# A change to a kernel

A Trainium2 kernel in raw Bass. Each change is traced through the code before it is run; then its result is given, and at the end why.

## The inputs

From the reference program:

~~~python
D_MODEL = 1024
BATCH = 1
SEQ = 128
DEPTH = 2
DEC_BATCH = 1
DEC_SEQ = 128
PAST_LEN = 128
GRID_W = 64
N_MIXERS = 2
EPS = 1e-6
D_RNN = 1280
LRU_BLOCKS = 16
LRU_BLOCK = D_RNN // LRU_BLOCKS
CONV_W = 4
CONV_LEFT = 2
LRU_C = 8.0
N_HEADS = 8
HEAD_DIM = 64
V_DIM = 2 * HEAD_DIM
QK_W = N_HEADS * 2 * HEAD_DIM
ROPE_PAIRS = HEAD_DIM // 4
ROPE_THETA = 10000.0
Q_BLOCK = 128
N_EXPERTS = 64
N_GROUPS = 8
TOPK_GROUPS = 4
TOP_K = 8
D_EXPERT = 256
D_SHARED = 256
ROUTED_SCALE = 2.5
kernel_name = 'hybrid_rglru_diffattn_moe_diffusion_step'
_drawn_inputs = setup_inputs
def setup_inputs(seed: int = 0) -> dict:
    key = jax.random.key(seed)
    ks = jax.random.split(key, 32)
    n_lru = (DEPTH + N_MIXERS - 1) // N_MIXERS
    n_attn = DEPTH // N_MIXERS
    D = D_MODEL
    def nrm(k, shape, scale):
        return jax.random.normal(k, shape, jnp.float32) * scale
    u = jax.random.uniform(ks[15], (n_lru, 2, D_RNN), jnp.float32, 0.9, 0.999)
    return {
        'x_prompt': nrm(ks[0], (BATCH, SEQ, D), 1.0),
        'x_sample': nrm(ks[1], (DEC_BATCH, DEC_SEQ, D), 1.0),
        'c': nrm(ks[2], (DEC_BATCH, D), 1.0),
        'state_lru': nrm(ks[3], (DEC_BATCH, n_lru, 2, D_RNN), 0.5),
        'cache_k': nrm(ks[4], (DEC_BATCH, n_attn, PAST_LEN, N_HEADS, 2 * HEAD_DIM), 1.0),
        'cache_v': nrm(ks[5], (DEC_BATCH, n_attn, PAST_LEN, N_HEADS, V_DIM), 1.0),
        'c_ctx': nrm(ks[6], (D,), 1.0),
        'mod_w': nrm(ks[7], (DEPTH, D, 6 * D), 0.5 * D ** -0.5),
        'mod_b': nrm(ks[8], (DEPTH, 6 * D), 0.02),
        'norm_g': 1.0 + nrm(ks[9], (DEPTH, 4, D), 0.05),
        'lru_w_in': nrm(ks[10], (n_lru, D, 2 * D_RNN), D ** -0.5),
        'lru_conv_w': nrm(ks[11], (n_lru, CONV_W, D_RNN), CONV_W ** -0.5),
        'lru_conv_b': nrm(ks[12], (n_lru, D_RNN), 0.02),
        'lru_gate_w': nrm(ks[13], (n_lru, 2, 2, LRU_BLOCKS, LRU_BLOCK, LRU_BLOCK), LRU_BLOCK ** -0.5),
        'lru_gate_b': nrm(ks[14], (n_lru, 2, 2, D_RNN), 0.1),
        'lru_lambda': jnp.log(u) - jnp.log1p(-u),
        'lru_w_out': nrm(ks[16], (n_lru, D_RNN, D), D_RNN ** -0.5),
        'attn_w_qkv': nrm(ks[17], (n_attn, D, 3 * QK_W), D ** -0.5),
        'attn_lambda': nrm(ks[18], (n_attn, 4, HEAD_DIM), 0.1),
        'attn_subln': 1.0 + nrm(ks[19], (n_attn, V_DIM), 0.05),
        'attn_w_o': nrm(ks[20], (n_attn, N_HEADS * V_DIM, D), (N_HEADS * V_DIM) ** -0.5),
        'moe_router': nrm(ks[21], (DEPTH, D, N_EXPERTS), D ** -0.5),
        'moe_router_bias': nrm(ks[22], (DEPTH, N_EXPERTS), 0.01),
        'moe_w_gate': nrm(ks[23], (DEPTH, N_EXPERTS, D, D_EXPERT), D ** -0.5),
        'moe_w_up': nrm(ks[24], (DEPTH, N_EXPERTS, D, D_EXPERT), D ** -0.5),
        'moe_w_down': nrm(ks[25], (DEPTH, N_EXPERTS, D_EXPERT, D), D_EXPERT ** -0.5),
        'shared_w_gate': nrm(ks[26], (DEPTH, D, D_SHARED), D ** -0.5),
        'shared_w_up': nrm(ks[27], (DEPTH, D, D_SHARED), D ** -0.5),
        'shared_w_down': nrm(ks[28], (DEPTH, D_SHARED, D), D_SHARED ** -0.5),
    }
def setup_inputs(seed=0):
    import zlib
    import numpy as np
    out = dict(_drawn_inputs(seed))
    spreads = {}
    factors = {}
    for name, (base, spread) in spreads.items():
        noise = np.random.default_rng([zlib.crc32(name.encode()), seed]).standard_normal(out[name].shape)
        drawn = base * np.exp(spread * noise) if base else spread * noise
        out[name] = __import__('jax').numpy.asarray(drawn.astype(out[name].dtype))
    for name, factor in factors.items():
        out[name] = (out[name] * factor).astype(out[name].dtype)
    return out
~~~

## The kernel

This version passes the check below. Parts that the changes do not touch are left out, as marked.

~~~python
import math
from collections import namedtuple
from contextlib import ExitStack
import numpy as np
import concourse.bass as bass
from concourse import mybir
F32 = mybir.dt.float32
I32 = mybir.dt.int32
U32 = mybir.dt.uint32
BF16 = mybir.dt.bfloat16
ALU = mybir.AluOpType
ACT = mybir.ActivationFunctionType
AX = mybir.AxisListType.X
P = 128
NS = 2
T = NS * P
D = 1024
KD = D // P
R = 1280
KR = R // P
BLK = 80
HALF = 640
H = 8
HD = 64
E = 64
NG = 8
TOPG = 4
# ... lines 28 to 35 stand in the diff
LAM0 = 0.8 - 0.6 * math.exp(-0.3)
SCALE = HD ** -0.5
RING = 4
SLOT = 6144
# ... lines 40 to 45 left out
N_EXPERT = (36, 112)
# ... lines 47 to 49 left out
G_START = [0, 0, 128, 256, 384]
G_END = [256, 384, 512, 640, 640]
G_OFF = [0, 256, 640, 1024, 1408]
G_HALF = 1664
GATE_BANKS = (0, 1, 2, 3, 7)
XM_BANKS = (5, 6, 2, 3)
G_INPUTS = [[k for k in range(5) if G_START[k] <= c * P < G_END[k]] for c in range(5)]
# ... lines 57 to 63 stand in the diff
    c[:, C_TRI:C_TRI + P] = np.triu(np.ones((P, P)))
    c[:, C_ONE:C_ONE + P] = 1.0
    c[:, C_IOTA:C_IOTA + 64] = np.arange(64)
    c[:, C_E] = np.arange(P)
    c[:, C_EPS] = EPS
# ... lines 69 to 74 stand in the diff
    ar = (t // 64).astype(np.float32)[:, None] * freqs
    ac = (t % 64).astype(np.float32)[:, None] * freqs
# ... lines 77 to 79 left out
SEMAPHORES = """
# ... lines 81 to 86 left out
win_done gelu_ready xr_ready xc_ready gate_summed gates_ready tanh_exp_done q_ready m_ready
# ... lines 88 to 95 stand in the diff
""".split()
PAIR_SEMAPHORES = """
# ... lines 98 to 103 stand in the diff
        self.eng, self.sem, self.n = eng, sem, 0
    def keep(self, ins):
        ins.then_inc(self.sem, 1)
        self.n += 1
    def settle(self):
        self.eng.wait_ge(self.sem, self.n)
def slot_value(n):
    expert = [e for n0 in N_EXPERT for e in range(n0, n0 + E)]
    silent = N_LEFT_OUT + tuple(range(N_GATE, N_GATE + RING))
    return sum(0 if m in silent else 32 if m in expert else 48 for m in range(n % RING, n + 1, RING))
def trunk(nc, a, outs):
    y_prompt, y_sample, new_state, new_k, new_v = outs
    ctx = ExitStack()
    with ctx:
        def sb(name, shape, dt=F32):
            return ctx.enter_context(nc.sbuf_tensor(name, shape, dt))
        sem = {name: ctx.enter_context(nc.semaphore(name)) for name in SEMAPHORES}
        s = namedtuple("Signals", SEMAPHORES)(**sem)
        extra = [namedtuple("Extra", ["loaded"] + PAIR_SEMAPHORES)(
            *[sem[f"x{L}_{n}"] for n in ["loaded"] + PAIR_SEMAPHORES]) for L in (0, 1)]
        ring = sb("ring", [P, RING, SLOT])
        con = sb("con", [P, C_N])
# ... lines 126 to 141 left out
        PS = ctx.enter_context(nc.psum_tensor("PS", [P, 8, 512], F32))
        ident, tri, ones = con[:, C_ID:C_ID + P], con[:, C_TRI:C_TRI + P], con[:, C_ONE:C_ONE + P]
        iota, ecol, epsc = con[:, C_IOTA:C_IOTA + 64], con[:, C_E:C_E + 1], con[:, C_EPS:C_EPS + 1]
# ... lines 145 to 176 left out
        xg, hE, hT2 = c(KD, P), c(F), c(2, P)
        c(D // 2)
# ... lines 179 to 194 stand in the diff
        shared_w = c(SLOT)
        oparts = [shared_w[:, q * (D // 2):(q + 1) * (D // 2)].bitcast(BF16) for q in range(3)]
# ... lines 197 to 203 stand in the diff
        qT, kT = c(H, NS, P), c(H, 3, P)
# ... lines 205 to 238 left out
        for st, dst in ((0, 2), (None, 0), (1, 1)):
# ... lines 240 to 244 left out
        def slot(n):
            return ring[:, n % RING]
        def loaded(eng, n):
# ... lines 248 to 256 left out
        def mod_copied(eng, m):
            if m in MOD_DVE:
                eng.wait_ge(s.mod_dve, MOD_DVE.index(m) + 1)
            if m in MOD_ACT:
                eng.wait_ge(s.mod_act, MOD_ACT.index(m) + 1)
# ... lines 262 to 268 left out
        def bc(ap, axis, n):
            v = ap.unsqueeze(axis)
            shape = list(v.shape)
            shape[axis] = n
# ... lines 273 to 278 stand in the diff
                with eng.If(count > 2):
                    with eng.Fori(1, XITEMS // 2) as i:
# ... lines 281 to 287 left out
        block = ctx.enter_context(nc.Block())
        @block.sync
        def _(eng):
            def load_rows(n, src, k, width):
                v = ring_view(n, k, width)
                done = sem[f"slot{n % RING}_loaded"]
# ... lines 294 to 296 left out
                else:
                    cut = {8: (0, 3, 6, 8), 5: (0, 2, 4, 5)}[k]
# ... lines 299 to 301 left out
            def load_gate_up(place, gate, up, done):
                v = place[:, 0:4096].rearrange("p (m n) -> p m n", m=2)
                for i, w in enumerate((gate, up)):
                    eng.dma_start(v[:, i, :], w.rearrange("(p k) f -> p (k f)", p=P)).then_inc(done, 16)
            def load_down(place, down, done):
                eng.dma_start(place[:, 4096:6144], down.rearrange("(p c) n -> p (c n)", p=P)).then_inc(done, 16)
            def load_shared(gate, up, down, done):
                v = shared_w[:, 0:4096].rearrange("p (k m f) -> p k m f", k=KD, m=2)
                for i, w in enumerate((gate, up)):
                    eng.dma_start(v[:, :, i, :], w.rearrange("(k p) f -> p k f", p=P)).then_inc(done, 16)
                eng.dma_start(shared_w[:, 4096:6144].rearrange("p (c n) -> p c n", c=2),
                              down.rearrange("(c p) n -> p c n", p=P)).then_inc(done, 16)
            def slot_sem(n):
                return sem[f"slot{n % RING}_loaded"]
            def moe_loads(L, free_router, free_shared, free_first):
# ... lines 317 to 320 left out
                for e in (3, 1, 0, 2) if L == 0 else (3, 0, 1, 2):
# ... lines 322 to 346 stand in the diff
            def load_mod(m):
# ... lines 348 to 352 left out
            for n in range(1, N_GATE):
                if n > RING:
                    eng.wait_ge(*used(n - RING))
# ... lines 356 to 361 left out
            for j in range(4):
# ... lines 363 to 365 left out
                src = a["lru_gate_w"][0, d, g].rearrange("(h b) i j -> b i h j", h=2)
                for b in range(8):
                    r = b * BLK
                    while r < (b + 1) * BLK:
                        k = r // P
                        end = min((k + 1) * P, (b + 1) * BLK)
                        col = G_OFF[k] + b * BLK - G_START[k]
                        eng.dma_start(store[r - k * P:end - k * P, :, col:col + BLK],
                                      src[b, r - b * BLK:end - b * BLK]).then_inc(sem[f"gate{j}_loaded"], 16)
# ... lines 375 to 388 left out
            for j in (2, 3, 0, 1, 4, 5):
# ... lines 390 to 396 stand in the diff
                          [:, :, j * 512:(j + 1) * 512], KD, 512)
# ... lines 398 to 412 left out
        def _(eng):
# ... lines 414 to 435 left out
        def _(eng):
            def mm(out, lhsT, rhs, first, last):
                return eng.matmul(out, lhsT, rhs, start=first, stop=last, skip_group_check=True)
# ... lines 439 to 550 left out
            def gather(sg_, j, Sb):
                eng.wait_ge(sg_.s_ready, j + 1)
                for half in range(2):
                    for i in range(4):
                        k = half * 4 + i
                        for part in range(3):
                            for st in range(NS):
                                ins = mm(PS[:, 6 + half, i * P:(i + 1) * P],
                                         parts[part][:, st * D + k * P:st * D + (k + 1) * P], Sb[:, st, :],
                                         part + st == 0, part + st == 3)
                    ins.then_inc(sg_.gathered, 1)
# ... lines 562 to 574 stand in the diff
                for fc in range(2):
                    ins = eng.transpose(PS[:, 7, fc * P:(fc + 1) * P], hE[:, fc * P:(fc + 1) * P], ident)
# ... lines 577 to 601 stand in the diff
                        ins = mm(PS[:, 2 * st + half, :], wT[buf][:, st * P:(st + 1) * P],
# ... lines 603 to 612 stand in the diff
                w = ring_view(N_ROUTER[L], KD, E)
                for k in range(KD):
# ... lines 615 to 631 left out
                for fc in range(2):
# ... lines 633 to 637 left out
                    if fc == 0:
                        eng.wait_ge(s.router_copied, L + 1)
                        eng.wait_ge(s.xm_dve, 2 * L + 1)
                        eng.wait_ge(s.mask_ready, L + 1)
                        mm(PS[:, 4, 0:E], tri, mask[:, 0, :], True, True)
                        mm(PS[:, 4, E:2 * E], ones, mask[:, 0, :], True, False)
# ... lines 644 to 672 stand in the diff
                    for half in range(2):
                        for fc in range(2):
# ... lines 675 to 713 stand in the diff
                mm(PS[:, 7, 0:64], ident, ones[:, 0:64], True, True).then_inc(s.y_done, 1)
# ... lines 715 to 802 left out
        def _(eng):
# ... lines 804 to 901 left out
            def copy_gathered(sg_, j):
                eng.wait_ge(sg_.gathered, 2 * j + 1)
                eng.copy(xg[:, 0:4, :].rearrange("p k n -> p (k n)"), PS[:, 6, :]).then_inc(sg_.xg_act, 1)
# ... lines 905 to 910 left out
            def moe(L):
# ... lines 912 to 928 left out
                eng.copy(parts[1], x32).then_inc(s.xm_act, 1)
# ... lines 930 to 954 stand in the diff
                    copy_hidden(xs, i)
                    copy_down(xs, i)
# ... lines 957 to 1014 left out
        def _(eng):
# ... lines 1016 to 1149 left out
            for d in range(2):
                eng.wait_ge(s.ix_ready, d + 1)
                for c in range(KR):
# ... lines 1153 to 1156 left out
                    for st in range(NS):
                        cut = slice(st * P, (st + 1) * P)
# ... lines 1159 to 1163 left out
                    if d:
# ... lines 1165 to 1167 left out
                        eng.tensor_tensor(gel[:, c, :], gel[:, c, :], HF[:, c, :], ALU.mult).then_inc(s.yT_ready, 1)
# ... lines 1169 to 1177 left out
            for n in range(4):
                L, q = divmod(n, 2)
                dve.keep(eng.tensor_tensor(gg[:, n], modT[:, L, 24 * q + 16:24 * q + 24],
                                           bc(gvec(L, 2 * q + 1), 2, NS), ALU.mult))
            dve.settle()
# ... lines 1183 to 1213 stand in the diff
            def rest_of_down(sg_, j):
# ... lines 1215 to 1219 left out
            def lowest_of_down(sg_, j):
                eng.wait_ge(sg_.o_act, 3 * j + 3)
                eng.tensor_tensor(oparts[2], orest, oparts[1], ALU.subtract).then_inc(sg_.o_dve, 1)
# ... lines 1223 to 1271 left out
            def moe(L):
# ... lines 1273 to 1280 left out
                def shared_hidden(fc):
# ... lines 1282 to 1342 stand in the diff
                        rest_of_down(s, j)
# ... lines 1344 to 1357 stand in the diff
                    rest_of_down(xs, i)
# ... lines 1359 to 1362 left out
            def rope_in_place(w):
                src = qkv[:, w, 1].rearrange("p (h a b j) -> p h a b j", h=2 * H, a=2, b=2)
# ... lines 1365 to 1370 left out
                src = qkv[:, w, 1].rearrange("p (h d) -> p h d", h=2 * H)
                dve.keep(eng.tensor_tensor(src, src, bc(con[:, C_COS:C_COS + HD], 1, 2 * H), ALU.mult))
                dve.settle()
                eng.tensor_tensor(qkv[:, w, 1], qkv[:, w, 1], rope[:, w], ALU.add).then_inc(s.roped, 1)
# ... lines 1375 to 1460 left out
~~~

## The check

Each version is built for the chip and then run in the instruction-level simulator with its race detector on. The run must end, and the outputs must be finite and agree with the reference within bounds. A version can fail by a data race, a semaphore race, a deadlock, NaN or inf, wrong values, a read of memory that it has not written, or a refusal by the build. The simulator fills memory that was never written with NaN and refuses most reads of bytes that still belong to an earlier tile.

## Change 1, to the kernel above

~~~diff
--- before.py
+++ after.py
@@ -28,8 +28,29 @@
 F = 256
 SLOTS = 64
 XITEMS = T * 8 // SLOTS
-ITEMS = E + XITEMS
-PAIRS = E // 2
+STATIC = 4
+BODY = "BABABABD"
+ROUNDS = 3
+PASSES = 2 + ROUNDS * len(BODY)
+COLS = 4 * PASSES
+ITEMS = COLS + 2 * XITEMS
+SUBS = {"A": (0, 0, 1, 1), "B": (0, 0, 1, 2), "D": (0, 0, 0, 1)}
+FIRST = [sum(SUBS[q][-1] + 1 for q in BODY[:i]) for i in range(len(BODY))]
+PER_ROUND = sum(SUBS[q][-1] + 1 for q in BODY)
+def column_ranks():
+    big, mid = iter(range(STATIC, STATIC + ROUNDS)), iter(range(STATIC + ROUNDS, E))
+    lanes = [[(0, 2), (1, 2)], [(2, 2), (3, 2)]]
+    n_mid = ROUNDS * (BODY.count("B") + 2 * BODY.count("A"))
+    small = iter(range(STATIC + ROUNDS + n_mid, E))
+    for _ in range(ROUNDS):
+        for kind in BODY:
+            if kind == "A":
+                lanes.append([(next(mid), 2), (next(mid), 2)])
+            elif kind == "B":
+                lanes.append([(next(mid), 2), (next(small), 1), (next(small), 1)])
+            else:
+                lanes.append([(next(big), 3), (next(small), 1)])
+    return [(rank, block) for places in lanes for rank, blocks in places for block in range(blocks)]
 EPS = 1e-6
 ROUTED = 2.5
 BIG = 3.0e38
@@ -57,7 +78,11 @@
 C_ID, C_TRI, C_ONE, C_IOTA, C_E, C_EPS, C_COS, C_SIN = 0, 128, 256, 384, 448, 449, 450, 514
 C_SEL = 578
 C_FOLD = 580
-C_N = 644
+C_RANK = 644
+C_PLACE = C_RANK + COLS
+C_KEY = C_PLACE + COLS
+C_STEP = C_KEY + 1
+C_N = C_STEP + 4
 def constants():
     c = np.zeros((P, C_N), np.float32)
     c[:, C_ID:C_ID + P] = np.eye(P)
@@ -69,6 +94,11 @@
     c[:, C_FOLD:C_FOLD + E] = np.tile(np.eye(E), (2, 1))
     for stream in range(NS):
         c[stream::32, C_SEL + stream] = 1.0
+    for i, (rank, block) in enumerate(column_ranks()):
+        c[:, C_RANK + i], c[:, C_PLACE + i] = rank, -1.0 - 32 * block
+    c[:, C_KEY] = E - 1 - np.arange(P)
+    c[0:STATIC, C_KEY] = 1e5 * (STATIC - np.arange(STATIC))
+    c[:, C_STEP:C_STEP + 4] = SLOTS * np.arange(4)
     pairs = HD // 4
     freqs = (10000.0 ** (-np.arange(pairs, dtype=np.float32) / pairs)).astype(np.float32)
     t = np.arange(P)
@@ -88,8 +118,8 @@
 ix_ready u_ready exps_done decay_ready yT_ready wout_half mixer_done
 state_ready state_turned state_copied state_stored rms_out x_new
 logits_done scores_ready xm_turned xm_dve xm_act xm_pool sh_summed sh_silu sh_h router_summed router_copied
-mask_ready ranks_done pos_ready nb_ready hi_done m_cols_ready ppT_turned ppT_ready
-xtable_done xtable_ready
+mask_ready ranks_done pos_ready plan_dve plan_pe ids_ready ppT_turned ppT_ready
+xtable_ready
 lam_ready qkv_summed qkv_act qkv_dve roped qk_turned qkT_act qkT_dve
 sc_done nm_ready p_ready w_ready wt_turned wt_ready pv_done o_copied o_squared o_rms o_normed oT_turned
 oT_act oT_dve wo_done kv_stored outputs_stored y_done
@@ -98,6 +128,8 @@
 s_ready gathered xg_act xg_dve gu_done silu_ready h_ready h_turned hT_ready down_done
 o_act o_dve wT_turned wT_ready scattered
 """.split()
+PLAN_DVE = {"keys_ready": 1, "cols_ready": 2, "nb_ready": 3, "m_cols_ready": 4}
+PLAN_PE = {"keys_spread": 1, "ids_done": 2, "hi_done": 3, "table_done": 4, "extra_done": 5}
 SEMAPHORES += PAIR_SEMAPHORES + [f"x{L}_{n}" for L in (0, 1) for n in ["loaded"] + PAIR_SEMAPHORES]
 class Steps:
     def __init__(self, eng, sem):
@@ -179,16 +211,18 @@
         S = [c(P).bitcast(BF16).rearrange("p (s n) -> p s n", s=NS) for _ in range(2)]
         wT = [c(P).bitcast(BF16) for _ in range(2)]
         wslot = c(8)
-        posI, com3 = c(ITEMS, NS), c(3 * ITEMS * NS // 2).bitcast(BF16).rearrange("p (s e q) -> p s e q", s=NS, q=3)
-        com_rest = c(NS, E)
+        posL, com3 = c(ITEMS, NS), c(3 * ITEMS * NS // 2).bitcast(BF16).rearrange("p (s e q) -> p s e q", s=NS, q=3)
+        com_rest = c(NS, COLS)
         shg, shh = c(2, T), c(2, T)
         scores, sel, masked, rep, mask, comb, pp = (c(NS, E) for _ in range(7))
         gtop = c(NS, NG, 8)
         gsc, gm8, idxf, gmask = c(NS, NG), c(NS, 8), c(NS, 8), c(NS, NG)
         eq = c(NS, NG, TOPG)
         wsum = c(NS, 2)
-        nb = c(1, 8)
-        M, bM = c(32), c(32)
+        nb = c(1, 16)
+        M, Mx, bM = c(COLS), c(XITEMS), c(XITEMS)
+        key, above = c(E), c(E)
+        xtab_place = c(COLS + XITEMS + 8)
         ppT, combT = c(T), c(T)
         sg = c(F)
         logitsT = sg
@@ -197,7 +231,8 @@
         orest = shared_w[:, 3 * (D // 2):3 * (D // 2) + D]
         ident16 = sb("ident16", [P, P // 2])[:, :].bitcast(BF16)
         idx = sb("idx", [P, NS, 8], U32)
-        xtab = sb("xtab", [1, 64], I32)
+        xtab = xtab_place.bitcast(I32)
+        X_IDS, X_COUNT = COLS, COLS + XITEMS
         c = Carve()
         qkv = c(3, NS, D)
         kv_c = c(2, D)
@@ -273,6 +308,12 @@
             return v.to_broadcast(shape)
         def ring_view(n, k, width):
             return slot(n)[:, 0:k * width].rearrange("p (k n) -> p k n", k=k)
+        ID_COL = [4 * i + SUBS[kind].index(q) for i, kind in enumerate(BODY) for q in range(SUBS[kind][-1] + 1)]
+        FREED = [(0, 1), (2, 3)] + [[m + RING for m in range(FIRST[i], FIRST[i] + SUBS[kind][-1] + 1)
+                                     if m + RING < PER_ROUND] for i, kind in enumerate(BODY[:-1])]
+        def lanes(kind, first):
+            cut = {"A": (0, 64, 128), "B": (0, 64, 96, 128), "D": (0, 64, 96, 128)}[kind]
+            return [(lo, hi - lo, (first + SUBS[kind][lo // 32]) % RING) for lo, hi in zip(cut, cut[1:])]
         def extra_pairs(eng, count, body):
             with eng.If(count > 0):
                 body(0)
@@ -322,25 +363,29 @@
                     eng.wait_ge(*free_first[e])
                     load_gate_up(ring[:, e], a["moe_w_gate"][L, e], a["moe_w_up"][L, e], slot_sem(e))
                     load_down(ring[:, e], a["moe_w_down"][L, e], sem[f"down{e}_loaded"])
-                with eng.Fori(1, E // RING) as it:
-                    for i in range(2):
-                        eng.wait_ge(s.gu_done, it * 2 + (L * PAIRS + i - 1))
-                        for q in (2 * i, 2 * i + 1):
-                            load_gate_up(ring[:, q], a["moe_w_gate"][L, it * RING + q], a["moe_w_up"][L, it * RING + q],
-                                         slot_sem(q))
-                        eng.wait_ge(s.down_done, it * 4 + 2 * (L * PAIRS + i - 1))
-                        for q in (2 * i, 2 * i + 1):
-                            load_down(ring[:, q], a["moe_w_down"][L, it * RING + q], sem[f"down{q}_loaded"])
+                eng.wait_ge(s.ids_ready, L + 1)
+                with eng.Fori(0, ROUNDS) as it:
+                    for p, taken in enumerate(FREED):
+                        done = it * len(BODY) + (L * PASSES + p + 1)
+                        experts = [eng.value_load(xtab[0:1, bass.ds(it * 4 * len(BODY) + (2 * 4 + ID_COL[m]), 1)],
+                                                  min_val=0, max_val=E - 1) for m in taken]
+                        eng.wait_ge(s.gu_done, done)
+                        for m, e in zip(taken, experts):
+                            load_gate_up(ring[:, m % RING], a["moe_w_gate"][L, e], a["moe_w_up"][L, e],
+                                         slot_sem(m % RING))
+                        eng.wait_ge(s.down_done, it * 2 * len(BODY) + 2 * (L * PASSES + p + 1))
+                        for m, e in zip(taken, experts):
+                            load_down(ring[:, m % RING], a["moe_w_down"][L, e], sem[f"down{m % RING}_loaded"])
             def extra_loads(L):
                 xs = extra[L]
-                eng.wait_ge(s.down_done, 2 * ((L + 1) * PAIRS - 1))
+                eng.wait_ge(s.down_done, 2 * (L + 1) * PASSES)
                 eng.wait_ge(s.xtable_ready, L + 1)
-                count = eng.value_load(xtab[0:1, 32:33], min_val=0, max_val=XITEMS)
+                count = eng.value_load(xtab[0:1, X_COUNT:X_COUNT + 1], min_val=0, max_val=XITEMS)
                 def load_pair(i):
                     if not isinstance(i, int):
                         eng.wait_ge(xs.down_done, i * 2)
                     for q in range(2):
-                        e = eng.value_load(xtab[0:1, bass.ds(i * 2 + q, 1)], min_val=0, max_val=E - 1)
+                        e = eng.value_load(xtab[0:1, bass.ds(i * 2 + (X_IDS + q), 1)], min_val=0, max_val=E - 1)
                         load_gate_up(ring[:, q], a["moe_w_gate"][L, e], a["moe_w_up"][L, e], xs.loaded)
                         load_down(ring[:, q], a["moe_w_down"][L, e], xs.loaded)
                 extra_pairs(eng, count, load_pair)
@@ -390,7 +435,7 @@
                 if j < 2:
                     eng.wait_ge(s.y_done, 1)
                 elif j < 4:
-                    eng.wait_ge(s.down_done, 2 * PAIRS)
+                    eng.wait_ge(s.down_done, 2 * PASSES)
                 else:
                     eng.wait_ge(s.qkv_summed, 2 * (j - 3))
                 load_rows(N_QKV + j, a["attn_w_qkv"][0].rearrange("(k p) n -> p k n", p=P)
@@ -562,13 +607,12 @@
             def gate_up(sg_, j, places, wait_loaded):
                 eng.wait_ge(sg_.xg_act, j + 1)
                 eng.wait_ge(sg_.xg_dve, j + 1)
-                wait_loaded(0)
-                wait_loaded(1)
+                wait_loaded()
                 for k in range(KD):
-                    for e in range(2):
-                        w = ring[:, places[e], 0:4096].rearrange("p (m k f) -> p k m f", m=2, k=KD)
-                        ins = mm(PS[e * 64:(e + 1) * 64, 6, :].rearrange("p (m f) -> p m f", m=2),
-                                 xg[:, k, e * 64:(e + 1) * 64], w[:, k], k == 0, k == KD - 1)
+                    for lo, n, q in places:
+                        w = ring[:, q, 0:4096].rearrange("p (m k f) -> p k m f", m=2, k=KD)
+                        ins = mm(PS[lo:lo + n, 6, :].rearrange("p (m f) -> p m f", m=2),
+                                 xg[:, k, lo:lo + n], w[:, k], k == 0, k == KD - 1)
                 ins.then_inc(sg_.gu_done, 1)
             def turn_hidden(sg_, j):
                 eng.wait_ge(sg_.h_ready, j + 1)
@@ -577,25 +621,24 @@
                 ins.then_inc(sg_.h_turned, 1)
             def down(sg_, j, places, wait_loaded):
                 eng.wait_ge(sg_.hT_ready, j + 1)
-                wait_loaded(0)
-                wait_loaded(1)
+                wait_loaded()
                 for half in range(2):
                     for fc in range(2):
-                        for e in range(2):
+                        for lo, n, q in places:
                             at = 4096 + fc * D + half * 512
-                            ins = mm(PS[e * 64:(e + 1) * 64, 4 + half, :], hT2[:, fc, e * 64:(e + 1) * 64],
-                                     ring[:, places[e], at:at + 512], fc == 0, fc == 1)
+                            ins = mm(PS[lo:lo + n, 4 + half, :], hT2[:, fc, lo:lo + n],
+                                     ring[:, q, at:at + 512], fc == 0, fc == 1)
                     ins.then_inc(sg_.down_done, 1)
             def turn_slots(sg_, item, j, buf):
                 eng.wait_ge(sg_.s_ready, j + 1)
                 eng.wait_ge(sg_.xg_dve, j + 1)
                 for st in range(NS):
                     mm(PS[:, 7, 256 + st * P:256 + (st + 1) * P], S[buf][:, st, :], ident16, st == 0, True)
-                    ins = mm(PS[:, 7, 0:6], S[buf][:, st, :],
-                             com3[:, st, bass.ds(item, 2), :].rearrange("p e q -> p (e q)"), False, st == 1)
+                    ins = mm(PS[:, 7, 0:12], S[buf][:, st, :],
+                             com3[:, st, bass.ds(item, 4), :].rearrange("p e q -> p (e q)"), False, st == 1)
                 ins.then_inc(sg_.wT_turned, 1)
             def scatter(sg_, j, st, buf):
-                eng.wait_ge(sg_.wT_ready, 3 * j + 1)
+                eng.wait_ge(sg_.wT_ready, 5 * j + 1)
                 for part in range(3):
                     eng.wait_ge((sg_.o_act, sg_.o_act, sg_.o_dve)[part], 3 * j + (2, 3, 3)[part])
                     for half in range(2):
@@ -603,10 +646,16 @@
                                  oparts[part][:, half * 512:(half + 1) * 512], False, False)
                 ins.then_inc(sg_.scattered, 1)
             def moe(L):
-                def static_gate_up(it, i):
-                    places = (2 * i, 2 * i + 1)
-                    gate_up(s, L * PAIRS + it * 2 + i, places, lambda e: eng.wait_ge(
-                        sem[f"slot{places[e]}_loaded"], it * 32 + slot_value(N_EXPERT[L] + places[e])))
+                def pass_gate_up(j, places, turn):
+                    def wait_loaded():
+                        for q, times in turn:
+                            eng.wait_ge(sem[f"slot{q}_loaded"], times * 32 + slot_value(N_EXPERT[L] + q))
+                    gate_up(s, j, places, wait_loaded)
+                def pass_down(j, places, turn):
+                    def wait_loaded():
+                        for q, times in turn:
+                            eng.wait_ge(sem[f"down{q}_loaded"], times * 16 + (L * 256 + 16))
+                    down(s, j, places, wait_loaded)
                 n = 2 * L + 1
                 norm_in(n)
                 loaded(eng, N_ROUTER[L])
@@ -644,29 +693,39 @@
                         mm(PS[:, 4, E:2 * E], tri, mask[:, 1, :], False, True)
                         mm(PS[0:E, 5, 0:1], mask[:, 0, :], ones[:, 0:1], True, False)
                         mm(PS[0:E, 5, 0:1], mask[:, 1, :], ones[:, 0:1], False, True).then_inc(s.ranks_done, 1)
-                eng.wait_ge(s.nb_ready, L + 1)
-                mm(PS[0:E, 5, 8:9], tri[0:E, 0:E], nb[0:E, 0, 4:5], True, True)
-                mm(PS[0:1, 5, 16:17], nb[0:E, 0, 4:5], ones[0:E, 0:1], True, True).then_inc(s.hi_done, 1)
                 eng.wait_ge(s.xm_act, 4 * (L + 1))
                 eng.wait_ge(s.xm_pool, 2 * (L + 1))
-                gather(s, L * PAIRS, S[0])
+                gather(s, L * PASSES, S[0])
+                eng.wait_ge(s.plan_dve, PLAN_DVE["keys_ready"] + 4 * L)
+                mm(PS[0:E, 5, 64:128], ones[0:E, 0:E], key[0:E, :], True, True).then_inc(s.plan_pe, 1)
                 eng.wait_ge(s.pos_ready, L + 1)
                 for st in range(NS):
                     eng.transpose(PS[0:E, 4, st * P:(st + 1) * P], pp[:, st, :], ident)
                     ins = eng.transpose(PS[0:E, 4, 256 + st * P:256 + (st + 1) * P], comb[:, st, :], ident)
                 ins.then_inc(s.ppT_turned, 1)
-                turn_slots(s, 0, L * PAIRS, 0)
-                static_gate_up(0, 0)
+                turn_slots(s, 0, L * PASSES, 0)
+                eng.wait_ge(s.plan_dve, PLAN_DVE["cols_ready"] + 4 * L)
+                mm(PS[0:1, 5, 128:128 + COLS], ecol[0:E, :], M[0:E, :], True, True).then_inc(s.plan_pe, 1)
+                pass_gate_up(L * PASSES, lanes("A", 0), [(0, 0), (1, 0)])
+                eng.wait_ge(s.plan_dve, PLAN_DVE["nb_ready"] + 4 * L)
+                mm(PS[0:E, 5, 8:9], tri[0:E, 0:E], nb[0:E, 0, 4:5], True, True)
+                mm(PS[0:1, 5, 16:17], nb[0:E, 0, 4:5], ones[0:E, 0:1], True, True).then_inc(s.plan_pe, 1)
                 sum_ggb(n, (2, 3, 2, 3))
-                eng.wait_ge(s.m_cols_ready, L + 1)
                 eng.wait_ge(s.ppT_ready, L + 1)
-                mm(PS[0:1, 5, 128:160], ecol[0:E, :], M[0:E, :], True, True)
-                for st in range(NS):
-                    mm(PS[:, 5, st * 32:(st + 1) * 32], ppT[0:E, st * P:(st + 1) * P], M[0:E, :], True, False)
-                    mm(PS[:, 5, st * 32:(st + 1) * 32], ones[0:E, :], bM[0:E, :], False, True)
-                    ins = mm(PS[:, 5, 64 + st * 32:64 + (st + 1) * 32], combT[0:E, st * P:(st + 1) * P],
+                for st in range(NS):
+                    at = st * 2 * COLS
+                    mm(PS[:, 4, at:at + COLS], ppT[0:E, st * P:(st + 1) * P], M[0:E, :], True, True)
+                    ins = mm(PS[:, 4, at + COLS:at + 2 * COLS], combT[0:E, st * P:(st + 1) * P],
                              M[0:E, :], True, True)
-                ins.then_inc(s.xtable_done, 1)
+                ins.then_inc(s.plan_pe, 1)
+                eng.wait_ge(s.plan_dve, PLAN_DVE["m_cols_ready"] + 4 * L)
+                mm(PS[0:1, 5, 256:288], ecol[0:E, :], Mx[0:E, :], True, True)
+                for st in range(NS):
+                    at = 288 + st * 64
+                    mm(PS[:, 5, at:at + 32], ppT[0:E, st * P:(st + 1) * P], Mx[0:E, :], True, False)
+                    mm(PS[:, 5, at:at + 32], ones[0:E, :], bM[0:E, :], False, True)
+                    ins = mm(PS[:, 5, at + 32:at + 64], combT[0:E, st * P:(st + 1) * P], Mx[0:E, :], True, True)
+                ins.then_inc(s.plan_pe, 1)
                 eng.wait_ge(s.sh_h, 2 * (L + 1))
                 w = shared_w[:, 4096:6144].rearrange("p (c n) -> p c n", c=2)
                 for st in range(NS):
@@ -675,39 +734,39 @@
                             ins = mm(PS[:, 2 * st + half, :], shh[:, fc, st * P:(st + 1) * P],
                                      w[:, fc, half * 512:(half + 1) * 512], fc == 0, False)
                 eng.wait_ge(s.xtable_ready, L + 1)
-                def group(it, first, last):
-                    for i in range(2):
-                        j = L * PAIRS + it * 2 + i
-                        places = (2 * i, 2 * i + 1)
-                        more = not (last and i == 1)
-                        if not (first and i == 0):
-                            static_gate_up(it, i)
-                        if not (first and i == 0):
-                            scatter(s, j - 1, 0, (i + 1) % 2)
-                        turn_hidden(s, j)
-                        if not (first and i == 0):
-                            scatter(s, j - 1, 1, (i + 1) % 2)
-                        if more:
-                            eng.wait_ge(s.hT_ready, j + 1)
-                            gather(s, j + 1, S[(i + 1) % 2])
-                        down(s, j, places, lambda e: eng.wait_ge(
-                            sem[f"down{places[e]}_loaded"], it * 16 + (L * 256 + 16)))
-                        if more:
-                            turn_slots(s, it * 4 + 2 * i + 2, j + 1, (i + 1) % 2)
-                group(0, True, False)
-                with eng.Fori(1, PAIRS // 2 - 1) as it:
-                    group(it, False, False)
-                group(PAIRS // 2 - 1, False, True)
-                for st in range(NS):
-                    scatter(s, (L + 1) * PAIRS - 1, st, 1)
+                def one_pass(j, i, places, turn, item, first=False, more=True):
+                    if not first:
+                        pass_gate_up(j, places, turn)
+                        for st in range(NS):
+                            scatter(s, j - 1, st, (i + 1) % 2)
+                    turn_hidden(s, j)
+                    if more:
+                        eng.wait_ge(s.hT_ready, j + 1)
+                        gather(s, j + 1, S[(i + 1) % 2])
+                    pass_down(j, places, turn)
+                    if more:
+                        turn_slots(s, item + 4, j + 1, (i + 1) % 2)
+                def one_round(it, last):
+                    for i, kind in enumerate(BODY):
+                        used_ = range(FIRST[i], FIRST[i] + SUBS[kind][-1] + 1)
+                        one_pass(it * len(BODY) + (L * PASSES + 2 + i), i, lanes(kind, FIRST[i]),
+                                 [(m % RING, it * (PER_ROUND // RING) + (1 + m // RING)) for m in used_],
+                                 it * 4 * len(BODY) + 4 * (2 + i), more=not (last and i == len(BODY) - 1))
+                for i in range(2):
+                    one_pass(L * PASSES + i, i, lanes("A", 2 * i), [(2 * i, 0), (2 * i + 1, 0)], 4 * i, first=i == 0)
+                with eng.Fori(0, ROUNDS - 1) as it:
+                    one_round(it, False)
+                one_round(ROUNDS - 1, True)
+                for st in range(NS):
+                    scatter(s, (L + 1) * PASSES - 1, st, 1)
                 xs = extra[L]
-                count = eng.value_load(xtab[0:1, 32:33], min_val=0, max_val=XITEMS)
+                count = eng.value_load(xtab[0:1, X_COUNT:X_COUNT + 1], min_val=0, max_val=XITEMS)
                 def extra_pair(i):
                     gather(xs, i, S[0])
-                    turn_slots(xs, i * 2 + E, i, 0)
-                    gate_up(xs, i, (0, 1), lambda e: eng.wait_ge(xs.loaded, i * 96 + 96))
+                    turn_slots(xs, i * 4 + COLS, i, 0)
+                    gate_up(xs, i, lanes("A", 0), lambda: eng.wait_ge(xs.loaded, i * 96 + 96))
                     turn_hidden(xs, i)
-                    down(xs, i, (0, 1), lambda e: None)
+                    down(xs, i, lanes("A", 0), lambda: None)
                     for st in range(NS):
                         scatter(xs, i, st, 0)
                 extra_pairs(eng, count, extra_pair)
@@ -930,25 +989,25 @@
                 for fc in range(2):
                     eng.wait_ge(s.sh_summed, 2 * L + fc + 1)
                     eng.activation(shg[:, fc, :], PS[:, fc, 0:T], ACT.Silu).then_inc(s.sh_silu, 1)
-                copy_gathered(s, L * PAIRS)
+                copy_gathered(s, L * PASSES)
                 eng.wait_ge(s.ppT_turned, L + 1)
                 act.keep(eng.copy(ppT[0:E, :], PS[0:E, 4, 0:T]))
                 eng.copy(combT[0:E, :], PS[0:E, 4, T:2 * T]).then_inc(s.ppT_ready, 1)
                 copy_ggb(n, (2, 3, 2, 3))
                 def group(it, last):
                     for i in range(2):
-                        j = L * PAIRS + it * 2 + i
+                        j = L * PASSES + it * 2 + i
                         silu(s, j)
                         copy_hidden(s, j)
                         if not (last and i == 1):
                             copy_gathered(s, j + 1)
                         copy_down(s, j)
-                with eng.Fori(0, PAIRS // 2 - 1) as it:
+                with eng.Fori(0, PASSES // 2 - 1) as it:
                     group(it, False)
-                group(PAIRS // 2 - 1, True)
+                group(PASSES // 2 - 1, True)
                 xs = extra[L]
                 eng.wait_ge(s.xtable_ready, L + 1)
-                count = eng.value_load(xtab[0:1, 32:33], min_val=0, max_val=XITEMS)
+                count = eng.value_load(xtab[0:1, X_COUNT:X_COUNT + 1], min_val=0, max_val=XITEMS)
                 def extra_pair(i):
                     copy_gathered(xs, i)
                     silu(xs, i)
@@ -1183,31 +1242,31 @@
             diagonals(0)
             residual(0)
             def one_hots(sg_, item, j, buf):
-                eng.tensor_tensor(S[buf].rearrange("p s (e n) -> p s e n", e=2),
-                                  bc(bc(iota, 1, 2), 1, NS),
-                                  bc(posI[:, bass.ds(item, 2), :].rearrange("p e s -> p s e"), 3, 64),
+                eng.tensor_tensor(S[buf].rearrange("p s (e n) -> p s e n", e=4),
+                                  bc(bc(iota[:, 0:32], 1, 4), 1, NS),
+                                  bc(posL[:, bass.ds(item, 4), :].rearrange("p e s -> p s e"), 3, 32),
                                   ALU.is_equal).then_inc(sg_.s_ready, 1)
             def copy_slots(sg_, j, buf):
                 eng.wait_ge(sg_.wT_turned, j + 1)
                 eng.tensor_copy(wT[buf], PS[:, 7, 256:512]).then_inc(sg_.wT_ready, 1)
-                for e in range(2):
-                    eng.tensor_reduce(wslot[e * 64:(e + 1) * 64, 0:1], PS[e * 64:(e + 1) * 64, 7, 3 * e:3 * e + 3],
+                for e in range(4):
+                    eng.tensor_reduce(wslot[e * 32:(e + 1) * 32, 0:1], PS[e * 32:(e + 1) * 32, 7, 3 * e:3 * e + 3],
                                       AX, ALU.add).then_inc(sg_.wT_ready, 1)
             def hidden(sg_, j):
                 eng.wait_ge(sg_.silu_ready, j + 1)
-                eng.wait_ge(sg_.wT_ready, 3 * j + 3)
+                eng.wait_ge(sg_.wT_ready, 5 * j + 5)
                 eng.scalar_tensor_tensor(out=hE.rearrange("p (c q) -> p c q", c=2),
                                          in0=sg.rearrange("p (q c) -> p c q", c=2), scalar=wslot[:, 0:1],
                                          in1=PS[:, 6, F:2 * F].rearrange("p (q c) -> p c q", c=2),
                                          op0=ALU.mult, op1=ALU.mult).then_inc(sg_.h_ready, 1)
-            def weight_parts(items, src, rest):
-                dve.keep(eng.tensor_copy(com3[:, :, items, 0], src))
-                dve.settle()
-                dve.keep(eng.tensor_tensor(rest, src, com3[:, :, items, 0], ALU.subtract))
-                dve.settle()
-                dve.keep(eng.tensor_copy(com3[:, :, items, 1], rest))
-                dve.settle()
-                return eng.tensor_tensor(com3[:, :, items, 2], rest, com3[:, :, items, 1], ALU.subtract)
+            def weight_parts(c3, src, rest):
+                dve.keep(eng.tensor_copy(c3(0), src))
+                dve.settle()
+                dve.keep(eng.tensor_tensor(rest, src, c3(0), ALU.subtract))
+                dve.settle()
+                dve.keep(eng.tensor_copy(c3(1), rest))
+                dve.settle()
+                return eng.tensor_tensor(c3(2), rest, c3(1), ALU.subtract)
             def copy_gathered(sg_, j):
                 eng.wait_ge(sg_.gathered, 2 * j + 2)
                 eng.tensor_copy(xg[:, 4:8, :].rearrange("p k n -> p (k n)"), PS[:, 7, :]).then_inc(sg_.xg_dve, 1)
@@ -1282,61 +1341,93 @@
                     eng.wait_ge(s.sh_silu, 2 * L + fc + 1)
                     eng.tensor_tensor(shh[:, fc, :], shg[:, fc, :], PS[:, fc, T:2 * T], ALU.mult)\
                        .then_inc(s.sh_h, 1)
-                shared_hidden(0)
+                def places(first, end, sub):
+                    return posL[:, first + sub:end:2, :].rearrange("p e s -> p s e")
+                def paired(first, end):
+                    return lambda q: com3[:, :, first:end, q].rearrange("p s (e two) -> p s e two", two=2)
                 eng.wait_ge(s.ranks_done, L + 1)
                 dve.settle()
                 dve.keep(eng.tensor_tensor(pp, PS[:, 4, 0:NS * E].rearrange("p (s e) -> p s e", s=NS), mask,
                                            ALU.mult))
-                dve.settle()
-                dve.keep(weight_parts(slice(0, E), comb, com_rest))
-                eng.tensor_scalar(posI[:, 0:E, :].rearrange("p e s -> p s e"), pp, -1.0, None, ALU.add)\
-                   .then_inc(s.pos_ready, 1)
-                eng.wait_ge(s.ranks_done, L + 1)
-                for i in range(3):
-                    dve.keep(eng.tensor_scalar(nb[0:E, 0, i:i + 1], PS[0:E, 5, 0:1], float(SLOTS * (i + 1)), None,
-                                               ALU.is_gt))
-                dve.settle()
-                dve.keep(eng.tensor_tensor(nb[0:E, 0, 3:4], nb[0:E, 0, 0:1], nb[0:E, 0, 1:2], ALU.add))
-                dve.settle()
-                eng.tensor_tensor(nb[0:E, 0, 4:5], nb[0:E, 0, 3:4], nb[0:E, 0, 2:3], ALU.add).then_inc(s.nb_ready, 1)
-                eng.wait_ge(s.pos_ready, L + 1)
-                dve.settle()
-                one_hots(s, 0, L * PAIRS, 0)
+                dve.keep(eng.scalar_tensor_tensor(out=nb[0:E, 0, 8:9], in0=PS[0:E, 5, 0:1], scalar=float(E),
+                                                  in1=con[0:E, C_KEY:C_KEY + 1], op0=ALU.mult, op1=ALU.add))
+                dve.settle()
+                dve.keep(eng.tensor_scalar(places(0, 2 * STATIC, 0), pp[:, :, 0:STATIC], -1.0, None, ALU.add))
+                dve.keep(eng.tensor_scalar(places(0, 2 * STATIC, 1), pp[:, :, 0:STATIC], -33.0, None, ALU.add))
+                eng.tensor_scalar(key[0:E, :], ident[0:E, 0:E], nb[0:E, 0, 8:9], None, ALU.mult)\
+                   .then_inc(s.plan_dve, 1)
+                dve.settle()
+                one_hots(s, 0, L * PASSES, 0)
+                shared_hidden(0)
+                weight_parts(paired(0, 2 * STATIC), bc(comb[:, :, 0:STATIC], 3, 2),
+                             com_rest[:, :, 0:2 * STATIC].rearrange("p s (e two) -> p s e two", two=2))\
+                    .then_inc(s.pos_ready, 1)
+                copy_gathered(s, L * PASSES)
+                eng.wait_ge(s.plan_pe, PLAN_PE["keys_spread"] + 5 * L)
+                dve.keep(eng.tensor_scalar(above[0:E, :], PS[0:E, 5, 64:128], nb[0:E, 0, 8:9], None, ALU.is_gt))
+                dve.settle()
+                dve.keep(eng.tensor_reduce(nb[0:E, 0, 9:10], above[0:E, :], AX, ALU.add))
+                dve.settle()
+                eng.tensor_scalar(M[0:E, :], con[0:E, C_RANK:C_RANK + COLS], nb[0:E, 0, 9:10], None, ALU.is_equal)\
+                   .then_inc(s.plan_dve, 1)
+                eng.wait_ge(s.plan_pe, PLAN_PE["ids_done"] + 5 * L)
+                eng.tensor_copy(xtab[0:1, 0:COLS], PS[0:1, 5, 128:128 + COLS]).then_inc(s.ids_ready, 1)
+                eng.wait_ge(s.plan_dve, PLAN_DVE["cols_ready"] + 4 * L)
+                dve.keep(eng.tensor_reduce(nb[0:E, 0, 10:11], M[0:E, :], AX, ALU.add))
+                dve.settle()
+                dve.keep(eng.tensor_scalar(nb[0:E, 0, 11:12], nb[0:E, 0, 10:11], -32.0, None, ALU.mult))
+                dve.settle()
+                dve.keep(eng.tensor_tensor(nb[0:E, 0, 7:8], PS[0:E, 5, 0:1], nb[0:E, 0, 11:12], ALU.add))
+                dve.settle()
+                dve.keep(eng.tensor_scalar(nb[0:E, 0, 0:4], con[0:E, C_STEP:C_STEP + 4], nb[0:E, 0, 7:8], None,
+                                           ALU.is_lt))
+                dve.settle()
+                eng.tensor_reduce(nb[0:E, 0, 4:5], nb[0:E, 0, 0:4], AX, ALU.add).then_inc(s.plan_dve, 1)
+                copy_slots(s, L * PASSES, 0)
                 diagonals(n)
                 shared_hidden(1)
-                eng.wait_ge(s.hi_done, L + 1)
-                eng.wait_ge(s.nb_ready, L + 1)
+                eng.wait_ge(s.plan_pe, PLAN_PE["hi_done"] + 5 * L)
+                eng.wait_ge(s.plan_dve, PLAN_DVE["nb_ready"] + 4 * L)
                 dve.keep(eng.tensor_copy(nb[0:E, 0, 6:7], PS[0:E, 5, 8:9]))
-                dve.keep(eng.tensor_copy(xtab[0:1, 32:33], PS[0:1, 5, 16:17]))
+                dve.keep(eng.tensor_copy(xtab[0:1, X_COUNT:X_COUNT + 1], PS[0:1, 5, 16:17]))
                 dve.settle()
                 dve.keep(eng.tensor_tensor(nb[0:E, 0, 5:6], nb[0:E, 0, 6:7], nb[0:E, 0, 4:5], ALU.subtract))
                 dve.settle()
-                dve.keep(eng.tensor_scalar(M[0:E, :], iota[0:E, 0:32], nb[0:E, 0, 6:7], None, ALU.is_lt))
+                dve.keep(eng.tensor_scalar(Mx[0:E, :], iota[0:E, 0:32], nb[0:E, 0, 6:7], None, ALU.is_lt))
                 dve.keep(eng.tensor_scalar(bM[0:E, :], iota[0:E, 0:32], nb[0:E, 0, 5:6], None, ALU.is_lt))
                 dve.settle()
-                dve.keep(eng.tensor_tensor(M[0:E, :], M[0:E, :], bM[0:E, :], ALU.subtract))
-                dve.settle()
-                dve.keep(eng.tensor_scalar(bM[0:E, :], iota[0:E, 0:32], nb[0:E, 0, 5:6], 1.0, ALU.subtract, ALU.add))
-                dve.settle()
-                eng.scalar_tensor_tensor(out=bM[0:E, :], in0=bM[0:E, :], scalar=-float(SLOTS), in1=M[0:E, :],
-                                         op0=ALU.mult, op1=ALU.mult).then_inc(s.m_cols_ready, 1)
-                copy_gathered(s, L * PAIRS)
-                copy_slots(s, L * PAIRS, 0)
-                eng.wait_ge(s.xtable_done, L + 1)
-                dve.keep(eng.tensor_copy(xtab[0:1, 0:32], PS[0:1, 5, 128:160]))
-                dve.keep(eng.tensor_scalar(posI[:, E:ITEMS, :].rearrange("p e s -> p s e"),
-                                           PS[:, 5, 0:64].rearrange("p (s x) -> p s x", s=NS), -1.0, None, ALU.add))
-                weight_parts(slice(E, ITEMS), PS[:, 5, 64:128].rearrange("p (s x) -> p s x", s=NS),
-                             com_rest[:, :, 0:XITEMS]).then_inc(s.xtable_ready, 1)
+                dve.keep(eng.tensor_tensor(Mx[0:E, :], Mx[0:E, :], bM[0:E, :], ALU.subtract))
+                dve.settle()
+                dve.keep(eng.tensor_scalar(bM[0:E, :], iota[0:E, 0:32], nb[0:E, 0, 5:6], -float(SLOTS),
+                                           ALU.subtract, ALU.mult))
+                dve.settle()
+                eng.scalar_tensor_tensor(out=bM[0:E, :], in0=bM[0:E, :], scalar=nb[0:E, 0, 11:12], in1=Mx[0:E, :],
+                                         op0=ALU.add, op1=ALU.mult).then_inc(s.plan_dve, 1)
+                table = PS[:, 4, 0:4 * COLS].rearrange("p (s w e) -> p w s e", s=NS, w=2)
+                eng.wait_ge(s.plan_pe, PLAN_PE["table_done"] + 5 * L)
+                dve.keep(eng.tensor_tensor(posL[:, 2 * STATIC:COLS, :].rearrange("p e s -> p s e"),
+                                           table[:, 0, :, 2 * STATIC:],
+                                           bc(con[:, C_PLACE + 2 * STATIC:C_PLACE + COLS], 1, NS), ALU.add))
+                dve.keep(weight_parts(lambda q: com3[:, :, 2 * STATIC:COLS, q], table[:, 1, :, 2 * STATIC:],
+                                      com_rest[:, :, 2 * STATIC:COLS]))
+                eng.wait_ge(s.plan_pe, PLAN_PE["extra_done"] + 5 * L)
+                dve.keep(eng.tensor_copy(xtab[0:1, X_IDS:X_IDS + XITEMS], PS[0:1, 5, 256:288]))
+                table = PS[:, 5, 288:416].rearrange("p (s w x) -> p w s x", s=NS, w=2)
+                for sub in range(2):
+                    dve.keep(eng.tensor_scalar(places(COLS, ITEMS, sub), table[:, 0], -1.0 - 32 * sub, None, ALU.add))
+                dve.settle()
+                weight_parts(paired(COLS, ITEMS), bc(table[:, 1], 3, 2),
+                             com_rest[:, :, 0:2 * XITEMS].rearrange("p s (e two) -> p s e two", two=2))\
+                    .then_inc(s.xtable_ready, 1)
                 eng.wait_ge(s.xtable_ready, L + 1)
                 eng.wait_ge(s.pos_ready, L + 1)
                 dve.settle()
                 def group(it, last):
                     for i in range(2):
-                        j = L * PAIRS + it * 2 + i
-                        item = it * 4 + 2 * i
+                        j = L * PASSES + it * 2 + i
+                        item = it * 8 + 4 * i
                         if not (last and i == 1):
-                            one_hots(s, item + 2, j + 1, (i + 1) % 2)
+                            one_hots(s, item + 4, j + 1, (i + 1) % 2)
                         hidden(s, j)
                         if not (last and i == 1):
                             copy_gathered(s, j + 1)
@@ -1344,14 +1435,14 @@
                         if not (last and i == 1):
                             copy_slots(s, j + 1, (i + 1) % 2)
                         lowest_of_down(s, j)
-                with eng.Fori(0, PAIRS // 2 - 1) as it:
+                with eng.Fori(0, PASSES // 2 - 1) as it:
                     group(it, False)
-                group(PAIRS // 2 - 1, True)
+                group(PASSES // 2 - 1, True)
                 xs = extra[L]
-                eng.wait_ge(s.scattered, 2 * (L + 1) * PAIRS)
-                count = eng.value_load(xtab[0:1, 32:33], min_val=0, max_val=XITEMS)
+                eng.wait_ge(s.scattered, 2 * (L + 1) * PASSES)
+                count = eng.value_load(xtab[0:1, X_COUNT:X_COUNT + 1], min_val=0, max_val=XITEMS)
                 def extra_pair(i):
-                    one_hots(xs, i * 2 + E, i, 0)
+                    one_hots(xs, i * 4 + COLS, i, 0)
                     copy_gathered(xs, i)
                     copy_slots(xs, i, 0)
                     hidden(xs, i)
~~~

### Trace

1. Hunks in order.
- Constants: STATIC=4, BODY "BABABABD", ROUNDS=3, PASSES=26, COLS=104, ITEMS=168, plus a rank/block table.
- `con` gains C_RANK, C_PLACE, C_KEY and C_STEP (213 more words).
- `plan_dve` (4 per layer) and `plan_pe` (5 per layer) replace several semaphores; `ids_ready` is new.
- The carve gets posL, com3, com_rest, nb, M, Mx, key, above and a carved `xtab`.
- SP: experts are loaded by id from `xtab`, three rounds through FREED.
- PE: lanes of 64 or 32 slots, `PS[:, 7, 0:12]`, planning matmuls in banks 4 and 5, and both scatters before turn_hidden.
- ACT: counts only.
- DVE: four-block one-hots, wT_ready 5 per pass, ranking of experts, tables.

2. Do the columns cover all experts? Sub-expert counts are B=3, A=2, D=2, so FIRST = 0,3,5,8,10,13,15,18 and PER_ROUND=20. 4+60=64. Ranks 4-6 are big, n_mid = 3*(4+6)=30 gives 7-36, and small takes 37-63: 27 = 3*(8+1). Each pass has four blocks: A 2+2, B 2+1+1, D 3+1. Closed: every rank appears once, with 1 to 3 blocks.

3. Lane geometry. `lanes("D")` cuts 0,64,96,128: sub 0 for rows 0-95, as 64 and 32, and sub 1 for 96-127. B gives subs 0,1,2. Outputs start at 0, 64 or 96, legal column tile positions. A start flag clears bits only in the quadrants written (Trainium skill, PSUM page), so the lanes of bank 6 do not clear each other, and all 128 rows are written.

4. SP slot reuse. FREED is (0,1), (2,3), (4,5,6), (7,8), (9,10,11), (12,13), (14,15,16), (17,18), (19). For it=0, p=0 the wait is gu_done 1 (plus 26L), and pass 0 used slots 0,1. At p=2 the wait is 3: round pass i=0 (j=2) used m=0,1,2, and slots 0,1,2 receive 4,5,6. At p=8 the wait is 9: j=8 used m=15,16,17, and 19 goes to slot 3, whose last user was 15. For it=1, p=0 the wait is 9: slots 0,1 were last used by m=16,17 in j=8. At p=1 the wait is 10: slots 2,3 by m=18,19 in j=9. For it=2, p=8 the wait is 25, the pass j=24. Down halves wait on 2x the same counts. No overwrite appears.

5. Can SP and PE wait on each other? Pass i=2 needs m=5,6,7; 7 is issued after j=3, the pass before it. The last D needs 19, issued after j=8. PE issues down(j) before gate_up(j+1). No cycle.

6. Load counts. Each slot gets 1+15=16 expert loads per layer, so `L * 256 + 16` and slot_value's 64 experts still fit. For m=19, it=2: times = 10+5 = 15, the last load. For m=0, it=0: 1. A slot's next load is issued only after its last one was consumed, so in-flight DMAs of different passes do not fill one another's count.

7. Id reads. The index is `it*32 + 8 + ID_COL[m]`; ID_COL for m=19 is 28+3=31, giving at most 103. `ids_ready` comes from the copy of `PS[0:1, 5, 128:232]`. DVE later writes columns 104-136 of `xtab`, disjoint from SP's reads. All id loads in a turn precede their use.

8. Ranking. The key is count*64+63-e, and static experts get +1e5 to +4e5, replacing the small term. The largest is under 420,000, exact in fp32, and keys are distinct. `ones` x diagonal puts key_j in every row; is_gt and a reduction give the rank. Static experts get 0-3 in order, matching the direct loads of 0-3. M is one-hot by rank.

9. Positions. pp is 1-based and 0 where unmasked; -1 and -33 select blocks 0 and 1, and C_PLACE holds -1-32*block. For extras, bM = (-64*(x-lo) - 32*blocks)*Mx, then -1 or -33 per half: slots continue after the static blocks. C_STEP < remainder gives ceil(rem/64), at most 4. Unmasked entries stay negative. The extra total is bounded only by the data against 32; even routing keeps it small.

10. DVE hazards in the plan. Nb 8 is settled before `key`; posL[0:8] before one_hots(0). M is settled by waiting cols_ready before nb 10; nb 11, 7, 0:4 have settles between them, and nb 4 is awaited by nb_ready. bM is rewritten only after a settle. com_rest[0:8] is read by the unkept pos_ready instruction and overwritten by the extra table: is that ordered? PE waits pos_ready before issuing the matmul that raises extra_done, which DVE awaits. Closed.

11. Banks 4 and 5. Keys matmul (5, 64:128) waits keys_ready, after DVE's count read. The ids matmul waits cols_ready, after DVE read 64:128. Then DVE reads 128:232 and 0:1 before nb_ready, which PE awaits before 8:9 and 16:17. Extra matmuls wait m_cols_ready, after those reads. Starts clear bits, not data, so column 0 survives. Bank 4: transposes wait pos_ready; the tables (0:416) wait ppT_ready, after ACT's copies; DVE reads bank 4 while PE writes bank 5. `down` writes both only after xtable_ready.

12. Plan deadlock? DVE: keys, one_hots, shared 0, pos_ready, copy_gathered, keys_spread, cols, ids, nb, copy_slots, diagonals, shared 1, hi, m_cols, tables. PE: gather, keys, transposes, turn_slots, ids, gate_up 0, hi, sum_ggb, table, extra. gate_up 0 needs only static loads and ACT's and DVE's copies; each wait has its producer earlier. The two lists interleave without a cycle. The waits in the left-out part of sum_ggb cannot be seen.

13. Pass pipeline. wT_ready is 1+4 per pass: scatter waits 5j+1, hidden 5j+5. Both scatters of j-1 now precede turn_hidden(j). ACT runs copy_down(j-1) before silu(j) and DVE lowest_of_down(j-1) before hidden(j), so neither needs turn_hidden(j). copy_slots(j+1) overwrites wT of j-1 after wT_turned j+2, and PE issued scatter(j-1) earlier; matmuls complete in program order (Trainium skill, TensorE page). copy_slots(j+1) follows hidden(j), and copy_gathered(j+1) between them waits for work after h_ready. Closed.

14. Tails. ACT and DVE run 12*2+2=26 passes. PE runs 2+16+8; the last item is 2*32+32+4=100, columns 100-103. Final scatter uses buffer 1, j=25 odd. scattered = 52 per layer. Extras: item 104+4i up to 164; loaded 96 per pair is 2*3*16.

15. Bank 7. turn_slots starts at 256:384, and the first 0:12 matmul finds clear bits and overwrites; the second stream accumulates. One start only. The reductions read rows e*32 with columns 3e:3e+3, matching S's `(e n)` layout.

16. Space and aliasing. The carve grows by roughly 820 words and `con` by 852 bytes; the total cannot be formed. The carved `xtab` shares memory with the mixer; SP's last read precedes its later qkv loads for slots 0,1 in program order, and PE's and ACT's reads precede their attention work. Left-out cache loads on another queue cannot be checked.

17. Weighing. No fault follows from the printed lines. The riskiest new access is SP's reload of slots across a round boundary, closed by `done = it * len(BODY) + (L * PASSES + p + 1)`. The remaining risks are the carved `xtab` against unseen attention writes, space and register use. The forecast is a pass.

Verdict before the run: it passes the check (chance of passing: 77 in 100).

### Result

The version passed the check. It also gave the right result on a Trainium2 chip.

## Why change 1 passed

A near version deadlocked:

~~~text
DeadlockException: Deadlock detected!
simulate(): machine quiescent with 42 timeline(s) still parked — deadlock:
  core 0 I-10936: parked on SemWait { wait: SyncWait { sync_type: semaphore, id: 210, ant_name: Some("gu_done"), wait_mode: sem_ge_reg, wait_value: None, wait_reg: Some("SP_tmp_310") }, receive_overhead_ns: 0 }
  core 0 I-11190: parked on SemWait { wait: SyncWait { sync_type: semaphore, id: 211, ant_name: Some("silu_ready"), wait_mode: sem_ge_reg, wait_value: None, wait_reg: Some("DVE_tmp_10080") }, receive_overhead_ns: 11 }
[cut]
~~~

From that version to this one:

~~~diff
--- before.py
+++ after.py
@@ -366,7 +366,6 @@
                 eng.wait_ge(s.ids_ready, L + 1)
                 with eng.Fori(0, ROUNDS) as it:
-                    for p in range(len(BODY)):
+                    for p, taken in enumerate(FREED):
                         done = it * len(BODY) + (L * PASSES + p + 1)
-                        taken = FREED[p]
                         experts = [eng.value_load(xtab[0:1, bass.ds(it * 4 * len(BODY) + (2 * 4 + ID_COL[m]), 1)],
                                                   min_val=0, max_val=E - 1) for m in taken]
~~~

The easiest place to break is the length of SP's refill loop. A round of eight passes consumes 20 loads (`PER_ROUND`), but `FREED` has nine entries: (0,1), (2,3), seven entries from `BODY[:-1]`, the last being (19). `for p, taken in enumerate(FREED):` runs all nine, so load 19 goes to slot 3 after `gu_done` reaches 9 in round 0.

The near version used `for p in range(len(BODY)):`, eight trips, and dropped load 19. In layer 0, slot 3 then gets 3, 7, 11 and 15 in round 0. The `D` pass, j=9, waits for a fifth round load (`1 + m // RING` with m=19). SP enters round 1, loads slots 0 and 1 at `done` = 9, then at p=1 waits for `gu_done` 10, which only pass 9 can raise. PE waits for slot 3, SP for PE.

The message shows SP parked on `gu_done` and DVE on `silu_ready`; the latter is likely `hidden` behind the same stalled pass. PE's line is cut and the printed lines give registers in place of wait values, so the round and slot follow from the code. The deciding rule also comes from the code: every load whose count PE awaits must be issued before SP waits on that pass.

The trace in hindsight. Steps 4 to 6 decided it: step 4 lists all nine entries with (19) at p=8, step 5 says the last `D` needs 19, issued after j=8, and step 6 counts 15 round loads per slot. Step 9 is false in "bounded only by the data against 32": 256 tokens with 8 experts each give 2048 assignments, and with the rank order of `column_ranks` the extra items cannot exceed 31. Steps 12 and 16 rested on left-out lines (`sum_ggb` waits, attention writes over the carved `xtab`, total space). The passing run settles these for the tested inputs in the simulator, and the reported chip run gave the right result.

To carry over. When a refill loop is driven by a table of freed slots, compare the table's length with the loop's trips and count the loads per slot against the consumer's last wait in a round.
